# A change to a kernel

A Trainium2 kernel in raw Bass. Each change is traced through the code before it is run; then its result is given, and at the end why.

## The inputs

From the reference program:

~~~python
D_MODEL = 1024
BATCH = 1
SEQ = 512
DEPTH = 1
CHUNK = 64
POOL_WIDTH = 1024
POOL_WINDOWS = (2, 4, 8, 16)
POOL_GROUPS = len(POOL_WINDOWS)
POOL_GROUP_WIDTH = POOL_WIDTH // POOL_GROUPS
HGRN_WIDTH = 1024
HGRN_EXPAND = 128
HGRN_HEADS = HGRN_WIDTH // HGRN_EXPAND
HGRN_HEAD_V = HGRN_WIDTH // HGRN_HEADS
MIX_WIDTH = POOL_WIDTH + HGRN_WIDTH
IN_WIDTH = 2 * POOL_WIDTH + 4 * HGRN_WIDTH
EPS = 1e-6
GRID_W = 64
CTX_LEN = 256
D_MIX = D_MODEL
C_CONV = D_MIX // 2
CONV_K = 31
N_HEADS = 8
QK_NOPE = 64
QK_ROPE = 32
V_DIM = 64
Q_LORA = 384
KV_LORA = 256
D_FF = 2816
FFN_K = 3
Q_BLOCK = 128
ROPE_THETA = 10000.0
LN_EPS = 1e-5
ALPHA = (2 * DEPTH) ** 0.25
BETA = (8 * DEPTH) ** -0.25
D_IN = 2 * C_CONV + Q_LORA + KV_LORA + QK_ROPE
SOFTMAX_SCALE = (QK_NOPE + QK_ROPE) ** -0.5
_drawn_inputs = setup_inputs
def setup_inputs(seed=0):
    out = dict(first_inputs(seed))
    for name, value in second_inputs(seed + 1).items():
        if name != "x":
            out[name + "_2"] = value
    return out
def setup_inputs(seed=0):
    import zlib
    import numpy as np
    out = dict(_drawn_inputs(seed))
    spreads = {}
    factors = {'ada_b': 4.357,
     'pool_scale': 5.366,
     'hgrn_norm_w': 4.186,
     'norm_post_w': 3.524,
     'ctx_2': 7.958,
     'b_ada_2': 3.485,
     'conv_dw_b_2': 8.0,
     'conv_ln_g_2': 7.4,
     'conv_ln_b_2': 40.026,
     'q_norm_g_2': 8.0,
     'kv_norm_g_2': 8.0,
     'b_o_2': 5.389,
     'ln1_b_2': 2.683,
     'ffn_dw_b_2': 8.0,
     'b_down_2': 5.698,
     'ln2_b_2': 2.823}
    for name, (base, spread) in spreads.items():
        noise = np.random.default_rng([zlib.crc32(name.encode()), seed]).standard_normal(out[name].shape)
        drawn = base * np.exp(spread * noise) if base else spread * noise
        out[name] = __import__('jax').numpy.asarray(drawn.astype(out[name].dtype))
    for name, factor in factors.items():
        out[name] = (out[name] * factor).astype(out[name].dtype)
    return out
~~~

## The kernel

This version passes the check below. Parts that the changes do not touch are left out, as marked.

~~~python
import numpy as np
from contextlib import ExitStack
import concourse.bass as bass
from concourse import mybir
F32 = mybir.dt.float32
F32R = mybir.dt.float32r
U8 = mybir.dt.uint8
ALU = mybir.AluOpType
ACTF = mybir.ActivationFunctionType
AX = mybir.AxisListType
MUL, ADD, SUB = ALU.mult, ALU.add, ALU.subtract
S = 512
D = 1024
EPS1 = 1e-6
EPS2 = 1e-5
# ... lines 16 to 25 left out
def stream_layout():
# ... lines 27 to 34 left out
    first = [("a", "ada_w", j + b) for j in range(0, 8, 2) for b in (8, 0)]
# ... lines 36 to 59 left out
    def rows(name, *tiles):
        w(*[(name, 0, r0, 2, [(c, 512)]) for r0, c in tiles])
# ... lines 62 to 103 left out
class Op:
    def __init__(self, ins):
        self.ins = ins
    def then_inc(self, sem, *names, by=1):
        sem.n += by
        for name in names:
            if self.ins is None:
                assert name not in sem.at, name
                sem.at[name] = sem.n
            assert sem.at[name] == sem.n, name
        if self.ins is not None:
            self.ins.then_inc(sem.handle, by)
        return self
class Eng:
    def __init__(self, e):
        self.e, self.seen = e, {}
    def wait_ge(self, sem, name=None):
        if self.e is None:
            return
        if isinstance(sem, tuple):
            if name is not None:
                having = [z for z in sem if name in z.at]
                assert having, name
                for z in having:
                    self.wait_ge(z, name)
            return
        value = sem.n if name is None else sem.at[name]
        if self.seen.get(id(sem), 0) < value:
            self.e.wait_ge(sem.handle, value)
            self.seen[id(sem)] = value
# ... lines 134 to 141 left out
    def mm3(self, o, lh, ll, rh, rl, first, last, skip=False):
        self.mm(o, lh, rh, first, False, skip)
        self.mm(o, lh, rl, False, False, skip)
        return self.mm(o, ll, rh, False, last, skip)
    def tr(self, o, i, idn):
        return self.put(lambda e: e.transpose(o, i, idn))
    def act(self, o, i, f, bias=0.0, scale=1.0, acc=None):
        if acc is not None:
            return self.put(lambda e: e.activation(o, i, f, bias=bias, scale=scale, accum_out=acc))
        if f == ACTF.Copy:
            return self.put(lambda e: e.activation(o, i, f))
        return self.put(lambda e: e.activation(o, i, f, bias=bias, scale=scale))
    def copy(self, o, i):
        return self.act(o, i, ACTF.Copy)
    def tt(self, o, a, b, op):
        return self.put(lambda e: e.tensor_tensor(o, a, b, op))
    def ts(self, o, a, s1, s2, o1, o2=None):
        if s2 is None:
            return self.put(lambda e: e.tensor_scalar(o, a, s1, None, o1))
        return self.put(lambda e: e.tensor_scalar(o, a, s1, s2, o1, o2))
    def stt(self, o, a, s, b, o1, o2):
        return self.put(lambda e: e.scalar_tensor_tensor(out=o, in0=a, scalar=s, in1=b, op0=o1, op1=o2))
    def dot(self, o, a, b, op, acc, scale=1.0, init=0.0):
        return self.put(lambda e: e.tensor_tensor_reduce(out=o, in0=a, in1=b, scale=scale, scalar=init, op0=op, op1=ADD,
                                                         accum_out=acc))
# ... lines 167 to 191 left out
    def of(self, name):
        return self.bufs[self.no.get(name, 0)]
# ... lines 194 to 208 left out
NRAW, NW = 3, 4
# ... lines 210 to 217 left out
LATER_ADA = [n for n, it in enumerate(LAY) if it[0] == "a" and n not in FIRST_ADA]
B_POOL, B_OUT, B_IN2, B_O, B_UP, B_DOWN = 32, 54, 72, 100, 108, 152
# ... lines 220 to 239 left out
class Sems:
    def __init__(self, nc, ctx):
        def sem(name):
            return Sem(ctx.enter_context(nc.semaphore(name)))
        self.par, self.idn, self.msk, self.cs = sem("s_par"), sem("s_idn"), sem("s_msk"), sem("s_cs")
# ... lines 245 to 249 left out
        self.p_blk = sem("p_blk")
        self.p_sm = sem("p_sm")
        self.a_w, self.v_w = sem("a_w"), sem("v_w")
        self.a_ev, self.v_ev = sem("a_ev"), sem("v_ev")
# ... lines 254 to 256 left out
        self.a_s, self.v_s, self.g_s = sem("a_s"), sem("v_s"), sem("g_s")
        self.v_st, self.a_st = sem("v_st"), sem("a_st")
# ... lines 259 to 261 left out
def vars_of(sems):
    out = []
    for z in (sems.par, sems.idn, sems.msk, sems.cs, sems.x, sems.ctx, sems.crow, sems.out, sems.vec, sems.row, sems.raw, sems.early, sems.p_blk, sems.p_sm,
              sems.a_w, sems.v_w, sems.a_ev, sems.v_ev, sems.a_ax, sems.v_ax, sems.a_h, sems.v_h, sems.v_ada,
              sems.a_s, sems.v_s, sems.g_s, sems.v_st, sems.a_st, sems.g_acc, sems.g_cv, sems.v_cv, sems.a_cv):
# ... lines 267 to 272 left out
def build_in(nc, ctx, A, out, consts, masks):
    def sb(name, shape, dt=F32, c=ctx):
        return c.enter_context(nc.sbuf_tensor(name, shape, dt))
    S_ = Sems(nc, ctx)
    EV, AX = (S_.a_ev, S_.v_ev), (S_.a_ax, S_.v_ax, S_.v_s)
# ... lines 278 to 284 left out
    WH = [sb(f"WH{i}", [128, 1024], F32R) for i in range(NW)]
    WL = [sb(f"WL{i}", [128, 1024], F32R) for i in range(NW)]
    XL = sb("XL", [128, 8, S])
    DG = sb("DG", [128, 512])
    PTA = sb("PTA", [128, 1536])
    acts = ExitStack()
    HH = sb("HH", [128, 8, S], F32R, acts)
    HL = sb("HL", [128, 8, S], F32R, acts)
    PB = [ctx.enter_context(nc.psum_tensor(f"PB{i}", [128, 1024], F32)) for i in range(4)]
    bank = [PB[i // 2][:, (i % 2) * 512:(i % 2) * 512 + 512] for i in range(8)]
    main, aux = Banks(bank[0:4]), Banks(bank[4:8])
    COL, r = {}, 0
    for name, n in PARAMS:
        COL[name] = r
        r += n
    def col(name, j=0, n=1):
        return PC[:, COL[name] + j:COL[name] + j + n]
    px = [0]
    def newcols(n):
        a = px[0]
        px[0] += n
        assert px[0] <= 256
        return PX[:, a:a + n]
    M1, M2, MC = newcols(24), newcols(48), newcols(16)
    LB, LT, OML, BX = newcols(8), newcols(8), newcols(8), newcols(4)
# ... lines 310 to 315 stand in the diff
    c1 = ExitStack()
    DH = sb("DH", [128, 2, S], F32R, c1)
    DL = sb("DL", [128, 2, S], F32R, c1)
    UPA = sb("UPA", [128, 3 * (16 + S)], F32, c1)
    mp = ExitStack()
    EARLY = sb("EARLY", [128, NEARLY, 2048], F32, mp)
    mp.close()
    MPH = sb("MPH", [128, 8, S], F32R, c1)
    MPL = sb("MPL", [128, 8, S], F32R, c1)
    TOT = sb("TOT", [128, 512], F32, c1)
    FAC = sb("FAC", [128, 64], F32, c1)
    MK = sb("MK", [128, 7 * 128], U8, c1)
    CR2 = sb("CR2", [128, D], F32, c1)
    HB = sb("HB", [128, 10, S], F32, c1)
    GP = sb("GP", [128, 2, S], F32, c1)
    AT = sb("AT", [128, S], F32, c1)
    KDT = sb("KDT", [128, S], F32, c1)
    E0 = sb("E0", [128, S], F32, c1)
    Q0 = sb("Q0", [128, S], F32, c1)
    QM = [Q0[:, :], E0[:, :]]
# ... lines 336 to 346 left out
    XLT = XL[:, :, :].rearrange("p (i a) n -> p i (a n)", i=4)
# ... lines 348 to 353 left out
    VEC = nc.dram_tensor("vectors", [5, D], F32).ap()
# ... lines 355 to 357 left out
    XC = sb("XC", [128, 2, D], F32, c2)
# ... lines 359 to 387 left out
    GOR, BOR = VGF[:, 0:D], VGF[:, D:2 * D]
    c2.close()
    acts.close()
    ROWS5 = sb("ROWS5", [128, 8 * D])
    ROWS = {name: ROWS5[:, n * D:n * D + D] for n, name in enumerate(("g2", "bd", "ln1_g_2", "ln2_g_2", "ln2_b_2"))}
# ... lines 393 to 396 left out
    YG = [PTA[:, 512 * i:512 * i + 512] for i in range(3)] + [sb("YG3", [128, S], F32, c3)[:, :]]
# ... lines 398 to 403 left out
    LS, LQ = LC[:, 0:8], LC[:, 8:16]
    LM, LV, LR, LT2 = (LC[:, 16 + 4 * i:20 + 4 * i] for i in range(4))
# ... lines 406 to 411 left out
    def js(j):
        return slice(j * 128, (j + 1) * 128)
# ... lines 414 to 437 left out
        return (main.of(q), S_.a_ev) if q in main.no else (aux.of(q), S_.a_ax)
# ... lines 439 to 446 left out
    def conv_plan():
        plan, ends, left, last = {}, {}, {0: 0}, None
# ... lines 449 to 469 left out
    def sp_prog(e):
        sp = Eng(e)
        def fetch(n):
# ... lines 473 to 480 left out
            sp.dma(raw_of(n)[:, 0:size], src).then_inc(raw_sem(n), n, by=16)
        for i in range(2):
            sp.dma(XLT[:, 2 * i:2 * i + 2, :], xtok[:, 2 * i:2 * i + 2, :]).then_inc(S_.x[i], "x", by=16)
        item = {b: n for n, b in LAST_BLOCK.items()}
        to_x2, to_ctx = item[57] + 2, item[67]
        for n in range(len(LAY)):
            fetch(n)
            if n == to_x2:
                sp.wait_ge(S_.v_ax, ("dg", 7))
                sp.wait_ge(S_.v_h, ("mix", 3))
                for i in range(2):
                    sp.dma(XT2[:, 2 * i:2 * i + 2, :], xtok[:, 2 * i:2 * i + 2, :]).then_inc(S_.x[2 + i], "x2", by=16)
            if n == to_ctx:
                sp.wait_ge(S_.p_blk, B_OUT + 5)
                sp.wait_ge(S_.v_h, ("d", 0, 1))
                sp.dma(XC[:, :, :], csrc).then_inc(S_.ctx, "ctx", by=16)
        for i in range(4):
            for c in range(2):
                sp.wait_ge(S_.v_s, ("out", i, c))
                cs = slice(512 * c, 512 * c + 512)
                sp.dma(out[i * 128:(i + 1) * 128, cs], XLT[:, i, cs]).then_inc(S_.out, ("out", i, c), by=16)
# ... lines 502 to 546 left out
        for nb in range(4, 32):
# ... lines 548 to 607 left out
    def act_prog(e):
        a = Eng(e)
        def split(nb):
# ... lines 611 to 614 left out
            if nb >= NW:
                a.wait_ge(S_.p_blk, nb - NW)
            a.copy(WH[nb % NW][:, 0:size], raw_of(n)[:, at:at + size]).then_inc(S_.a_w, nb)
        def after(nb):
            split(nb + NW)
            a.wait_ge(S_.p_blk, nb)
        def hgrn(h, step):
            Vb, Kb, Bb, Qb, Gb = head_bufs(h)
            if step == -5:
                a.wait_ge(S_.p_sm, ("vt", h))
                a.copy(Vb, aux.of(("vt", h))).then_inc(S_.a_ax, ("vt", h))
            if -3 <= step < 3:
                l = step + 4
                half, blk = 1 << (l - 1), 1 << l
# ... lines 629 to 632 left out
                a.copy(Xv[:, :, 0:half], Kv[:, :, 0:half]).then_inc(S_.a_s, ("xk", h, l))
                a.wait_ge(S_.v_s, ("uq", h, l))
                a.copy(Xv[:, :, half:blk], Qv[:, :, half:blk]).then_inc(S_.a_s, ("xq", h, l))
            elif step == 7:
# ... lines 637 to 639 left out
                a.copy(KDT[:, :], aux.of(("kt", h))).then_inc(S_.a_ax, ("kt", h))
# ... lines 641 to 651 left out
        def gates(h):
            Vb, Kb, Bb, Qb, Gb = head_bufs(h)
            a.act(Kb, main.of(("z", h, 1)), ACTF.Sigmoid).then_inc(S_.a_ev, ("z", h, 1))
# ... lines 655 to 657 left out
            a.act(Kb, Kb, ACTF.Identity, bias=OML[:, h:h + 1], scale=LT[:, h:h + 1]).then_inc(S_.a_s, ("k", h))
# ... lines 659 to 729 left out
        def mix(kk, src, name, gate=None):
# ... lines 731 to 771 left out
        for p, nb in ((2, 36), (1, 42), (0, 48)):
# ... lines 773 to 784 left out
        def y_squares(i, h):
            hs = slice(512 * h, 512 * h + 512)
            a.wait_ge(S_.v_st, ("gy", i, h))
            a.wait_ge(S_.a_st)
            a.act(XR[3], y_bank(i, h), ACTF.Square, scale=2.0 ** -5, acc=FY2[:, 4 * h + i:4 * h + i + 1])\
                .then_inc(S_.a_ev if ("y", i, h) in main.no else S_.a_ax, ("y", i, h))
            a.act(Q0[:, :], XLT[:, i, hs], ACTF.Square, scale=2.0 ** -5, acc=FE[:, 4 * h + i:4 * h + i + 1])\
                .then_inc(S_.a_st, ("gy2", i, h))
        def h_tile(stage, k, c, bias, scale):
# ... lines 794 to 801 left out
            a.act(tscr(k, c), bk[:, 256 * (k % 2):256 * (k % 2) + 256], ACTF.Identity, bias=bias[:, k:k + 1],
                  scale=scale[:, k:k + 1]).then_inc(read, (stage, k, c), *[q] * (k % 2))
            a.wait_ge(read)
            a.copy(MH[:, k, cs], tscr(k, c)).then_inc(S_.a_h, (stage, k, c))
        def shifted(i):
            a.wait_ge(S_.v_s, ("r3", i // 2))
            a.wait_ge(S_.v_st, ("xg", i, 1))
            a.act(XLT[:, i, :], XLT[:, i, :], ACTF.Identity, bias=R3[:, i:i + 1], scale=R2[:, i:i + 1])\
                .then_inc(S_.a_s, ("u", i))
        def vectors_out(name, n, rows, dst, done):
            a.wait_ge(S_.p_sm, name)
            a.copy(rows[0:8, 0:128 * n], aux.of(name)[0:8, 0:128 * n]).then_inc(S_.a_ax, name)
            a.wait_ge(S_.a_ax, name)
            a.dma(dst.rearrange("n (j p) -> j n p", p=128), rows[0:8, 0:128 * n].rearrange("j (n p) -> j n p", p=128))\
                .then_inc(S_.vec, done, by=16)
        for nb in range(B_OUT, B_OUT + 14):
# ... lines 818 to 825 left out
            elif nb == B_OUT + 2:
                a.wait_ge(S_.vec, "g1")
                a.wait_ge(S_.p_sm, ("qs", 7))
                for c in range(2):
                    a.dma(G1R[c], VEC[0:1, 512 * c:512 * c + 512].partition_broadcast(128)).then_inc(S_.row, *["g1"] * c, by=16)
            elif nb in (B_OUT + 4, B_OUT + 5):
                pool_mix(0, nb - B_OUT - 4, nb)
            elif nb in (B_OUT + 6, B_OUT + 7):
# ... lines 834 to 838 left out
                a.wait_ge(S_.a_st)
                a.act(PTA[:, 0:D], XC[:, i, :], ACTF.Identity, scale=2.0 ** -10, acc=CST[:, i:i + 1]).then_inc(S_.a_st)
                a.wait_ge(S_.a_st)
                a.act(PTA[:, 0:D], XC[:, i, :], ACTF.Square, scale=2.0 ** -5, acc=CST[:, 2 + i:3 + i])\
                    .then_inc(S_.a_st, ("cst", i))
# ... lines 844 to 848 left out
            if nb in (B_OUT + 11, B_OUT + 12):
                for i in range(2):
                    a.wait_ge(S_.x[2 + i], "x2")
                for i in ((0, 1) if nb == B_OUT + 11 else (2, 3)):
                    a.wait_ge(S_.a_st)
                    a.act(PTA[:, 0:D], XT2[:, i, :], ACTF.Identity, scale=2.0 ** -10, acc=MX[:, i:i + 1])\
                        .then_inc(S_.a_st, ("mx", i))
        def ctx_tile(k):
# ... lines 857 to 859 left out
            if k == 0:
                a.wait_ge(S_.a_st)
# ... lines 862 to 866 left out
        def ctx_high(k):
            a.wait_ge(S_.a_ev if k < 6 else S_.a_ax, ("hctile", k))
            a.wait_ge(S_.p_blk, B_OUT + 13)
# ... lines 870 to 895 left out
        for k in range(8):
            h_tile("h2", k, 1, M2, SC1)
            if k == 3:
                a.wait_ge(S_.p_sm, "kvc")
                a.wait_ge(S_.v_s, ("x1", 3))
                a.copy(CKV[:, :, 0:NCTX], main.of("kvc")[:, :].rearrange("p (m n) -> p m n", m=2)).then_inc(S_.a_ev, "kvc")
        def glu(j, nb):
            a.wait_ge(S_.p_blk, nb + 1)
            a.wait_ge(S_.g_s, "vp")
            a.act(VP[:, j, 15:15 + S], main.of(("u2", j, 1)), ACTF.Sigmoid).then_inc(S_.a_ev, ("u2", j, 1))
        a.dma(CS[:, :], consts[:, 704:704 + NKEY]).then_inc(S_.cs, "cs", by=16)
        split(76)
        a.wait_ge(S_.p_blk, 74)
        a.copy(CKV[:, 0, NCTX:NKEY], main.of(("kv", 0))).then_inc(S_.a_ev, ("kv", 0))
        a.wait_ge(S_.a_ev)
        a.wait_ge(S_.v_h, ("h2", 7, 1))
        a.act(PTA[:, 0:NKEY], CKV[:, 0, :], ACTF.Square).then_inc(S_.a_s, ("kvq", 0))
# ... lines 913 to 916 left out
        a.copy(CKV[:, 1, NCTX:NKEY], main.of(("kv", 1))).then_inc(S_.a_ev, ("kv", 1))
        a.wait_ge(S_.a_ev)
        a.act(PTA[:, NKEY:2 * NKEY], CKV[:, 1, :], ACTF.Square).then_inc(S_.a_s, ("kvq", 1))
        split(80)
        def latent(m):
            split(77 + m + NW)
            a.wait_ge(S_.p_blk, 77 + m)
            a.copy(CQ[:, m, :], main.of(("cq", m))).then_inc(S_.a_ev, ("cq", m))
# ... lines 925 to 927 left out
            a.act(TMP[:, 512:1024] if m else TMP[:, 0:512], CQ[:, m, :], ACTF.Square).then_inc(S_.a_s, ("cqq", m))
# ... lines 929 to 939 left out
        for i in range(3):
            a.wait_ge(S_.p_blk, 76)
# ... lines 942 to 954 left out
        def key_high(h):
            for part, (lo, hi) in enumerate(((NCTX, NKEY), (0, NCTX))):
                a.wait_ge(S_.p_blk, KEY_BLOCK[h // 2])
# ... lines 958 to 962 left out
        def query_high(h):
            a.wait_ge(S_.v_ev, ("q", h))
# ... lines 965 to 967 left out
        def value_tiles(g, q):
            if q < 2:
                a.wait_ge(S_.p_sm, ("v", g, q))
            else:
                a.wait_ge(S_.p_blk, VALUE_BLOCK[g])
# ... lines 973 to 979 left out
        def maxima(h, j):
# ... lines 981 to 984 left out
            a.act(DGR[h % 2][:, js(j)], IDN[:, :], ACTF.Identity, scale=NM[:, c:c + 1]).then_inc(S_.a_s, ("dgr", h, j))
        def power_of(h, t):
# ... lines 987 to 990 left out
            a.act(PR[s % 3], main.of(("s", h, t)), ACTF.Exp, scale=SCALE).then_inc(S_.a_ev, ("s", h, t))
# ... lines 992 to 1000 left out
        def divisors(*pairs, between=None):
            for p in pairs:
                a.wait_ge(S_.a_ax, ("ov", 2 * p + 1))
                a.act(SU[p % 2], SU[p % 2], ACTF.Ln).then_inc(S_.a_s, ("sul", p))
            if between:
                between()
            for p in pairs:
                a.wait_ge(S_.a_s, ("sul", p))
                a.act(SU[p % 2], SU[p % 2], ACTF.Exp, scale=-1.0).then_inc(S_.a_s, ("su", p))
# ... lines 1010 to 1012 left out
        def conv_square(j):
            a.wait_ge(S_.v_cv, ("cv", j))
            a.act(VP[:, j, 0:512], CV[:, j, :], ACTF.Square).then_inc(S_.a_cv, ("sq", j))
        after(86)
        query_high(0)
        a.act(ONESR, IDN[:, :], ACTF.Identity, bias=1.0, scale=0.0).then_inc(S_.a_s, "onesr")
# ... lines 1019 to 1023 left out
        a.act(NM[:, 8:9], NPOW[:, 0:1], ACTF.Exp).then_inc(S_.a_s)
# ... lines 1025 to 1061 left out
        a.wait_ge(S_.vec, "g2")
        for n, row in enumerate((GOR, BOR)):
            a.dma(row, VEC[1 + n:2 + n, :].partition_broadcast(128)).then_inc(S_.row, *["o"] * n, by=16)
# ... lines 1065 to 1073 left out
        for j in range(4):
            a.wait_ge(S_.v_cv, ("cn", j))
            a.act(CV[:, j, :], CV[:, j, :], ACTF.Silu, bias=col("conv_ln_b_2", j), scale=col("conv_ln_g_2", j))\
# ... lines 1077 to 1079 left out
        def r_square(stage, i, h):
            a.wait_ge(S_.v_st, (stage, "r", i, h))
            a.wait_ge(S_.a_st)
            x = TMP[:, 512:1024] if stage == "o" else YG[3]
            a.act(x, XLT[:, i, 512 * h:512 * h + 512], ACTF.Square, scale=2.0 ** -5, acc=LQ[:, 4 * h + i:4 * h + i + 1])\
                .then_inc(S_.a_st, (stage, "q", i, h))
        for nb in range(B_O + 1, B_O + 4):
# ... lines 1087 to 1104 left out
        for j in range(22):
            ys = [YG[(2 * j + m) % 4] for m in range(2)]
            for m in range(2):
                nb = B_UP + 2 * j + m
                if nb >= B_UP + 3:
                    split(nb + NW)
                a.wait_ge(S_.p_blk, nb)
                if j < 2:
                    a.wait_ge(S_.v_h, ("h3", 7, 1))
                else:
                    a.wait_ge(*((S_.v_s, ("gv", j - 2)) if m else (S_.v_h, ("f", j - 2))))
                a.act(ys[m], main.of(("up", j, m)), ACTF.Identity, bias=col("ffn_dw_b_2", 22 * m + j),
                      scale=tap(1, 22 * m + j)).then_inc(S_.a_s, ("up", j, m))
            a.wait_ge(S_.v_ev, ("up", j, 0))
            a.act(ys[0], ys[0], ACTF.Silu).then_inc(S_.a_s, ("gs", j))
            a.wait_ge(S_.v_s, ("gv", j))
            a.copy(AH[:, j, :], ys[0]).then_inc(S_.a_h, ("f", j))
        a.wait_ge(S_.p_blk, B_DOWN - 1)
        for n, (name, row) in enumerate(ROWS.items()):
            src = VEC[3 + n:4 + n, :] if n < 2 else A["rows"][0:1, (3 + n - 2) * D:(4 + n - 2) * D]
            a.dma(row, src.partition_broadcast(128)).then_inc(S_.row, *["f"] * (n == 4), by=16)
        for nb in range(B_DOWN, len(BLOCKS) - NW):
            split(nb + NW)
# ... lines 1128 to 1135 stand in the diff
            if nb >= len(BLOCKS):
                return
            n, at, size = BLOCKS[nb]
            v.wait_ge(S_.a_w, nb)
            i = nb % NW
            v.tt(WL[i][:, 0:size], raw_of(n)[:, at:at + size], WH[i][:, 0:size].bitcast(F32), SUB).then_inc(S_.v_w, nb)
        def after(nb):
            split(nb + NW)
            v.wait_ge(S_.p_blk, nb)
        def dot(n, i, vec):
            _, name, j = LAY[n]
            w = raw_of(n)[:, D * i:D * i + D]
            dst, bias = (M1, "ada_b") if name == "ada_w" else (MC if vec == "cc" else M2, "b_ada_2")
            v.wait_ge(raw_sem(n), n)
            v.wait_ge(S_.a_s, "c" if vec == "c" else "c2")
            if vec == "cc":
                v.wait_ge(S_.v_ada)
            last = (i, vec) == dots_of(n)[-1]
            v.put(lambda e: e.tensor_tensor_reduce(
                out=PROD if vec == "cc" else w, in0=w, in1=ROW[vec], scale=1.0, scalar=col(bias, j + i), op0=MUL, op1=ADD,
                accum_out=dst[:, j + i:j + i + 1])).then_inc(S_.v_ada, (name, j + i, vec), *[("item", n)] * last)
        def dots(nb, t):
            for what in DOTS.get((nb, t), ()):
                dot(*what)
        def diag(dst, cols, n, name):
            for j in range(n):
                op = v.ts(dst[:, js(j)], IDN[:, :], cols[:, j:j + 1], None, MUL)
            op.then_inc(S_.v_s, ("diag", name))
        def lo(dst, src, hi, ready, name):
            v.wait_ge(S_.a_h, ready)
# ... lines 1166 to 1169 left out
        for i in (1, 3):
# ... lines 1171 to 1173 left out
            v.dot(NORM2[2], XLT[:, i, :], XLT[:, i, :], MUL, sct(0)[:, i:i + 1], scale=1.0 / D).then_inc(S_.v_s, ("xsq", i))
        v.wait_ge(S_.a_s, ("xsq", 2))
        v.wait_ge(S_.v_s, ("xsq", 3))
        v.ts(sct(0)[:, 8:12], sct(0)[:, 0:4], EPS1, None, ADD).then_inc(S_.v_s, "xv")
# ... lines 1178 to 1180 left out
        def first_dots(p, shift):
            for n in FIRST_ADA:
                if LAY[n][2] == 2 * p + 8 * (1 - shift):
                    for i, vec in dots_of(n):
                        dot(n, i, vec)
        def scales(p):
            ks = slice(2 * p, 2 * p + 2)
            v.wait_ge(S_.v_ada, ("ada_w", 2 * p + 9, "c"))
            v.wait_ge(S_.v_ada, ("ada_w", 2 * p + 1, "c"))
            v.stt(A1[:, ks], M1[:, 8 + 2 * p:10 + 2 * p], 1.0, col("norm_pre_w", 2 * p, 2), ADD, MUL)\
# ... lines 1191 to 1216 left out
        def hgrn(h, step):
            Vb, Kb, Bb, Qb, Gb = head_bufs(h)
            Qm = QM[h % 2]
            def up(l):
                half, blk = 1 << (l - 2), 1 << (l - 1)
# ... lines 1222 to 1230 left out
                v.tt(Kv[:, :, 0:half], Kv[:, :, 0:half], f[:, :, 1:2].broadcast_to([128, n, half]), MUL).then_inc(S_.v_s, ("uk", h, l))
# ... lines 1232 to 1234 left out
            def sc(l):
                half, blk = (0, 128) if l == 0 else (1 << (l - 1), 1 << l)
# ... lines 1237 to 1274 left out
            elif step == 14:
                v.wait_ge(S_.a_ax, ("o", h))
                v.ts(sct(h % 2)[:, 0:4], sct(h % 2)[:, 8:12], 1.0 / 128, EPS1, MUL, ADD).then_inc(S_.v_s, ("st", h))
# ... lines 1278 to 1295 left out
        v.ts(OML, LB, -1.0, 1.0, MUL, ADD).then_inc(S_.v_s, "lb")
        first = LATER_ADA[0]
# ... lines 1298 to 1315 left out
        def tail(p, m):
# ... lines 1317 to 1320 left out
            v.stt(src[:, 16:], src[:, 16:], 1.0 / wd, UP[0][:, 16:], MUL, SUB).then_inc(S_.v_s, ("pd", p, m))
            lo(DL[:, m, :], src[:, 16:], DH[:, m, :], ("d", p, m), ("d", p, m))
        def pool_mix(p, m, nb):
            v.wait_ge(S_.p_blk, nb)
# ... lines 1325 to 1327 left out
            bks, sem = (main, S_.v_ev) if p else (aux, S_.v_ax)
            v.stt(x, bks.of(("pm", p, m)), col("pool_scale", kk), x, MUL, MUL).then_inc(sem, ("pm", p, m))
# ... lines 1330 to 1340 left out
        for nb in range(32, 36):
# ... lines 1342 to 1345 left out
        for p, nb in ((2, 36), (1, 42), (0, 48)):
# ... lines 1347 to 1360 left out
        def tile_done(name, i, h, first, second):
            if h and i < 3:
                v.wait_ge(S_.p_sm, (name, i))
            else:
                v.wait_ge(S_.p_blk, second if h else first)
        def gated(i, h):
# ... lines 1367 to 1375 left out
            v.dot(XLT[:, i, hs], y_bank(i, h), G1R[h], MUL, FGY[:, col_]).then_inc(S_.v_st, ("gy", i, h))
            v.wait_ge(S_.v_st, ("gy", i, h))
            v.dot(E0[:, :], XLT[:, i, hs], XT2[:, i, hs], MUL, FXG[:, col_], scale=1.0 / D).then_inc(S_.v_st, ("xg", i, h))
        for nb in range(B_OUT, B_OUT + 14):
# ... lines 1380 to 1389 left out
            elif nb == B_OUT + 7:
                v.wait_ge(S_.a_st, ("cst", 1))
                v.tt(CST[:, 4:6], CST[:, 0:2], CST[:, 0:2], MUL).then_inc(S_.v_s)
                v.wait_ge(S_.v_s)
                v.stt(CST[:, 2:4], CST[:, 2:4], EPS2, CST[:, 4:6], ADD, SUB).then_inc(S_.v_s, "cv4")
                v.wait_ge(S_.g_s, "cpow")
                v.stt(CST[:, 6:8], CST[:, 0:2], -1.0, CST[:, 4:6], MUL, MUL).then_inc(S_.v_s, "cm")
            elif nb == B_OUT + 8:
# ... lines 1398 to 1401 left out
                v.stt(BD, col("ln1_b_2", 0, 8), ALPHA, BD, MUL, ADD).then_inc(S_.v_s, "bd")
                v.ts(SC1, M2[:, 8:16], 1.0, None, ADD)
                v.ts(SC2, M2[:, 32:40], 1.0, None, ADD)
                v.ts(SC1C, MC[:, 8:16], 1.0, None, ADD).then_inc(S_.v_s, "sc")
            if nb in (B_OUT + 11, B_OUT + 12):
                for i in ((0, 1) if nb == B_OUT + 11 else (2, 3)):
                    v.wait_ge(S_.v_st)
                    v.dot(XSQ2, XT2[:, i, :], XT2[:, i, :], MUL, BX[:, i:i + 1], scale=1.0 / D).then_inc(S_.v_st, ("bx", i))
# ... lines 1410 to 1413 left out
        def before_power(c):
            cs, cs2 = slice(2 * c, 2 * c + 2), slice(4 + 2 * c, 6 + 2 * c)
            v.wait_ge(S_.a_st, ("gy2", 2 * c + 1, 1))
            v.stt(VY[:, cs], FY2[:, cs], EPS1, FY2[:, cs2], ADD, ADD).then_inc(S_.v_s, ("vy", c))
            v.wait_ge(S_.v_st, ("xg", 2 * c + 1, 1))
# ... lines 1419 to 1421 left out
        def before_second(c):
# ... lines 1423 to 1425 left out
            v.wait_ge(S_.a_st, ("mx", 3))
            v.wait_ge(S_.v_st, ("bx", 3))
# ... lines 1428 to 1432 left out
            v.stt(ex, md, 2.0, ex, MUL, ADD).then_inc(S_.v_s)
# ... lines 1434 to 1437 left out
            v.stt(ex, ex, EPS2, bx, ADD, ADD).then_inc(S_.v_s)
            v.wait_ge(S_.v_s)
            v.tt(ex, ex, sq, SUB).then_inc(S_.v_s, ("ex", c))
        def after_second(c):
# ... lines 1442 to 1444 left out
            v.stt(R3[:, cs], MM[:, cs], -1.0, RR[:, cs], MUL, MUL).then_inc(S_.v_s, ("r3", c))
        def x1(i):
            v.wait_ge(S_.a_s, ("u", i))
            v.stt(XLT[:, i, :], XT2[:, i, :], RR[:, i:i + 1], XLT[:, i, :], MUL, ADD).then_inc(S_.v_s, ("x1", i))
# ... lines 1449 to 1481 left out
        def conv(place):
            for j, k in CONV[place]:
                if k == 0:
                    if j == 3:
                        v.wait_ge(S_.vec, "g2")
                    v.wait_ge(S_.v_ev, ("u2", j, 0))
# ... lines 1488 to 1492 left out
        def glu(j, nb):
            v.wait_ge(S_.a_ev, ("u2", j, 1))
            v.wait_ge(S_.p_blk, nb)
            v.tt(VP[:, j, 15:15 + S], VP[:, j, 15:15 + S], main.of(("u2", j, 0)), MUL).then_inc(S_.v_ev, ("u2", j, 0))
        def roped(part):
            lo_, hi = ((NCTX, NKEY), (0, NCTX))[part]
            n, z = hi - lo_, main.of(("kr", part))
            v.wait_ge(S_.p_blk, 76)
            v.wait_ge(S_.cs, "cs")
            v.tt(TMPQ[64:96, 0:n], z[96:128, 0:n], CS[96:128, lo_:hi], MUL)
            v.tt(KR[64:96, lo_:hi], z[64:96, 0:n], CS[64:96, lo_:hi], MUL).then_inc(S_.v_ev, ("kr", part))
            v.wait_ge(S_.v_ev, ("kr", part))
# ... lines 1505 to 1519 left out
        v.ts(RS[:, 0:6], aux.of("rk")[:, 0:6], 1.0 / 256, EPS2, MUL, ADD).then_inc(S_.v_ax, "rk")
# ... lines 1521 to 1544 left out
        for i in range(3):
            v.wait_ge(S_.a_h, ("kr", i))
            v.tt(KL[i][64:128, :], KR[64:128, :], KH[i][64:128, :].bitcast(F32), SUB).then_inc(S_.v_h, ("kr", i))
            if i == 0:
                v.wait_ge(S_.p_sm, "rq")
                v.ts(sct(0)[:, 0:4], aux.of("rq")[:, 0:4], 1.0 / 384, EPS2, MUL, ADD).then_inc(S_.v_ax, "rq")
# ... lines 1551 to 1574 left out
        def query(h):
            v.wait_ge(S_.p_blk, QUERY_BLOCK[h])
            if h:
                v.wait_ge(S_.v_h, ("q", h - 1))
            v.tt(TMPQ[:, :], main.of(("q", h)), CS[:, NCTX:NKEY], MUL).then_inc(S_.v_ev, ("q", h))
        def query_low(h):
            lo(QL[h % 3], TMPQ[:, :], QH[h % 3], ("q", h), ("q", h))
        def key_low(h):
            v.wait_ge(S_.a_h, ("k", h))
            for part, (lo_, hi) in enumerate(((NCTX, NKEY), (0, NCTX))):
                z = main.of(("k", h // 2, part))[64 * (h % 2):64 * (h % 2) + 64, 0:hi - lo_]
                v.tt(KL[h % 3][0:64, lo_:hi], z, KH[h % 3][0:64, lo_:hi].bitcast(F32), SUB)\
                    .then_inc(S_.v_ev, *[("k", h // 2, part)] * (h % 2), *[("kl", h)] * part)
# ... lines 1588 to 1643 left out
        v.ts(cv_, st[:, 4:8], 1.0 / 512, EPS2, MUL, ADD).then_inc(S_.v_ax, "cvs")
# ... lines 1645 to 1651 left out
        v.stt(cq_, cm, -1.0, cr, MUL, MUL).then_inc(S_.v_s)
# ... lines 1653 to 1655 left out
        for j in range(4):
            v.wait_ge(S_.p_sm, "cvd1")
            v.tt(CV[:, j, :], CV[:, j, :], aux.of("cvd1"), MUL).then_inc(S_.v_cv)
            v.wait_ge(S_.p_sm, "cvd2")
            v.wait_ge(S_.v_cv)
            v.tt(CV[:, j, :], CV[:, j, :], aux.of("cvd2"), ADD).then_inc(S_.v_cv, ("cn", j))
# ... lines 1662 to 1667 left out
        v.ts(CNT[:, 0:1], CNT[:, 0:1], 1.0, None, MUL).then_inc(S_.v_ax, "cvd1", "cvd2")
        def residual(stage, i, h, z, gate, x):
            hs = slice(512 * h, 512 * h + 512)
            done = S_.v_ax if h == (stage == "o") else S_.v_ev
            v.wait_ge(S_.v_st)
            v.tt(x, z, gate[:, hs], MUL).then_inc(done, (stage + "y", i, h))
            v.wait_ge(done, (stage + "y", i, h))
            v.dot(XLT[:, i, hs], XLT[:, i, hs], x, ADD, LS[:, 4 * h + i:4 * h + i + 1])\
                .then_inc(S_.v_st, (stage, "r", i, h))
        def ln_cols(stage, lo_, hi):
            cs, cs2 = slice(lo_, hi), slice(4 + lo_, 4 + hi)
            m, var, q = (z[:, cs] for z in (LM, LV, LT2))
            v.wait_ge(S_.v_st, (stage, "r", hi - 1, 1))
            v.tt(m, LS[:, cs], LS[:, cs2], ADD).then_inc(S_.v_s)
            v.wait_ge(S_.v_s)
            v.ts(m, m, 1.0 / D, None, MUL).then_inc(S_.v_s)
            v.wait_ge(S_.v_s)
            v.tt(q, m, m, MUL)
            v.wait_ge(S_.a_st, (stage, "q", hi - 1, 1))
            v.stt(var, LQ[:, cs], EPS2, LQ[:, cs2], ADD, ADD).then_inc(S_.v_s, (stage, "m", lo_))
            v.wait_ge(S_.v_s)
            v.tt(var, var, q, SUB).then_inc(S_.v_s, (stage, "v", lo_))
        def ln_apply(lo_, hi):
            cs = slice(lo_, hi)
            v.wait_ge(S_.g_s, ("o", "pow", lo_))
            v.stt(LT2[:, cs], LM[:, cs], -1.0, LR[:, cs], MUL, MUL).then_inc(S_.v_s)
            v.wait_ge(S_.v_s)
            for i in range(lo_, hi):
                v.ts(XLT[:, i, :], XLT[:, i, :], LR[:, i:i + 1], LT2[:, i:i + 1], MUL, ADD).then_inc(S_.v_s, ("x2", i))
        v.wait_ge(S_.row, "o")
        for i in range(4):
            v.stt(XLT[:, i, :], XLT[:, i, :], ALPHA, BOR, MUL, ADD).then_inc(S_.v_st)
# ... lines 1700 to 1703 left out
        for nb in range(B_O + 1, B_O + 4):
# ... lines 1705 to 1712 left out
        ln_cols("o", 0, 2)
# ... lines 1714 to 1720 left out
        ln_cols("o", 2, 4)
# ... lines 1722 to 1727 left out
        for k in range(8):
            h_low("h3", k, 1)
        for i in range(3):
            split(B_UP + i + NW)
        for j in range(22):
            ys = [YG[(2 * j + m) % 4] for m in range(2)]
            for m in range(2):
                nb = B_UP + 2 * j + m
                if nb >= B_UP + 3:
                    split(nb + NW)
                y, z = ys[m], main.of(("up", j, m))
                v.wait_ge(S_.a_s, ("up", j, m))
                v.stt(y[:, 1:S], z[:, 0:S - 1], tap(0, 22 * m + j), y[:, 1:S], MUL, ADD).then_inc(S_.v_s, ("dw", j, m))
                v.wait_ge(S_.v_s, ("dw", j, m))
                v.stt(y[:, 0:S - 1], z[:, 1:S], tap(2, 22 * m + j), y[:, 0:S - 1], MUL, ADD)\
                    .then_inc(S_.v_ev, ("up", j, m))
            v.wait_ge(S_.a_s, ("gs", j))
            v.wait_ge(S_.v_ev, ("up", j, 1))
            v.tt(ys[0], ys[0], ys[1], MUL).then_inc(S_.v_s, ("gv", j))
            lo(AL[:, j, :], ys[0], AH[:, j, :], ("f", j), ("f", j))
# ... lines 1748 to 1758 stand in the diff
                cs = slice(512 * c, 512 * c + 512)
                v.wait_ge(S_.g_s, ("f", "pow", g0))
                v.wait_ge(S_.v_s, ("fg", i, c))
                v.stt(XLT[:, i, cs], XLT[:, i, cs], LR[:, i:i + 1], row_of["ln2_b_2"][:, cs], MUL, ADD)\
                    .then_inc(S_.v_s, ("out", i, c))
        row_of = ROWS
        for nb in range(B_DOWN, len(BLOCKS) - NW):
            split(nb + NW)
            if B_DOWN + 2 <= nb < B_DOWN + 6:
                i = nb - B_DOWN - 2
                v.wait_ge(S_.row, "f")
                v.stt(XLT[:, i, :], XLT[:, i, :], ALPHA, row_of["ln1_g_2"], MUL, MUL).then_inc(S_.v_st)
                v.wait_ge(S_.v_st)
                v.tt(XLT[:, i, :], XLT[:, i, :], row_of["bd"], ADD).then_inc(S_.v_st)
            if nb == B_DOWN + 12:
                v.wait_ge(S_.v_h, ("f", 21))
                for i in range(4):
                    f_residual(i, 0)
        f_residual(0, 1)
        f_residual(1, 1)
        ln_cols("f", 0, 2)
        f_out(0, 0)
        f_out(1, 0)
# ... lines 1782 to 1789 stand in the diff
        def take(name, at=None):
            bk = main.take(name, at)
            if main.before(name) is not None:
                pe.wait_ge(EV, main.before(name))
            return bk
        def take_aux(name, at=None):
            bk = aux.take(name, at)
            if aux.before(name) is not None:
                pe.wait_ge(AX, aux.before(name))
            return bk
        def sums(bk, src, n, c, first=None, last=True, skip=False):
            for j in range(n):
                op = pe.mm(bk[:, c + j:c + j + 1], src[:, js(j)], ONES[:, 0:1],
                           True if first is None else first and j == 0, last, skip)
            return op
        def spread(name, src, n, ready, bk=None):
            bk = take_aux(name) if bk is None else bk
            pe.wait_ge(S_.v_s, ("diag", ready))
            pe.mm(bk[:, 0:128 * n], ONES[:, :], src[:, 0:128 * n], True, True).then_inc(S_.p_sm, name)
        def tiles(bk, nb, xh, xl, ks, nk, tick=None, first=True, last=True, ready=None, sem=None, w=128, part=None,
                  order=None):
            wh, wl = WH[nb % NW], WL[nb % NW]
            pe.wait_ge(S_.v_w, nb)
            for i, k in enumerate(order or range(nk)):
                if ready:
                    pe.wait_ge(sem or S_.v_h, ready(k))
                op = pe.mm3(bk, wh[:, k * w:(k + 1) * w], wl[:, k * w:(k + 1) * w], xh(k), xl(k),
                            first and i == 0, last and i == nk - 1)
                if i == nk - 1:
                    if part is None:
                        op.then_inc(S_.p_blk, nb)
# ... lines 1821 to 1830 left out
        def x_tile(k):
            bk = take_aux(("xh", k), k % 4)
            pe.wait_ge(S_.v_s, ("diag", "xd"))
            for i in range(4):
                op = pe.mm(bk[:, js(i)], XLT[:, i, js(k)], DG[:, js(i)], True, True)
            op.then_inc(S_.p_sm, ("xh", k))
        zs = [take(("z", 0, b)) for b in range(4)]
        def first_tile(b, k):
            wh, wl = WH[b], WL[b]
            pe.wait_ge(S_.v_w, b)
            pe.wait_ge(S_.v_h, ("h", k))
            op = pe.mm3(zs[b], wh[:, js(k)], wl[:, js(k)], hh(k), hl(k), k == 0, k == 7)
            if k == 7:
                op.then_inc(S_.p_blk, b)
# ... lines 1845 to 1862 left out
        def hgrn(h, step):
            Vb, Kb, Bb, Qb, Gb = head_bufs(h)
            def sc(bk, l, at, n):
                half, blk = (0, 64) if l == 0 else (1 << (l - 1), 1 << l)
                k, q = (Kb, Qb) if l == 0 else (EW[l - 1], EW[l - 1])
                for c in range(8):
                    cs, rs = slice(64 * c, 64 * c + 64), slice(64 * (c % 2), 64 * (c % 2) + 64)
                    op = pe.mm(bk[rs, at + n * c:at + n * c + n], k[:, cs],
                               q[:, cs].rearrange("p (n b) -> p n b", b=blk)[:, :, half:blk], True, True)
                return op
            if step == -6:
                bk = take_aux(("vt", h))
                pe.wait_ge(S_.a_ev, ("z", h, 0))
                for j in range(4):
                    op = pe.tr(bk[:, js(j)], Vb[:, js(j)], IDN[:, :])
# ... lines 1878 to 1930 left out
        def pool_mix(p, m, nb):
            tiles(take(("pm", p, m)) if p else take_aux(("pm", p, m)), nb, lambda k: DH[:, k, :], lambda k: DL[:, k, :], (), 2,
                  ready=lambda k: ("d", p, k))
# ... lines 1934 to 1942 left out
        for p, nb in ((2, 36), (1, 42), (0, 48)):
# ... lines 1944 to 1949 left out
        def rows(bks, nb, xs, first, last, which=range(4), done=True):
            wh, wl = WH[nb % NW], WL[nb % NW]
            pe.wait_ge(S_.v_w, nb)
            for q, (xh, xl, ready) in enumerate(xs):
                cs = slice(512 * q, 512 * q + 512)
                pe.wait_ge(*ready)
                for i in which:
                    op = pe.mm3(bks[i], xh[:, js(i)], xl[:, js(i)], wh[:, cs], wl[:, cs], first and q == 0, last and q == 1)
            if done:
                op.then_inc(S_.p_blk, nb)
            return op
        def by_token(bks, blocks, name, alone=False, turn=None, early=()):
            for i in range(4):
                for n, (nb, xs) in enumerate(blocks):
                    if turn and i == 3 and n == 3:
                        turn()
                    if n == 0 and i in early:
                        continue
                    op = rows(bks, nb, xs, alone and n == 0, n == 3, (i,), i == (2 if early and n == 0 else 3))
                if i < 3:
                    op.then_inc(S_.p_sm, (name, i))
# ... lines 1971 to 1976 left out
        ys = [take(("y", i, 0)) for i in range(3)] + [take_aux(("y", 3, 0))]
# ... lines 1978 to 1987 left out
        ys = [take(("y", 0, 1))] + [take_aux(("y", i, 1), (at + 4 - i) % 4) for i in (1, 2, 3)]
# ... lines 1989 to 2000 left out
        def turn_tiles(stage, c, src, ready, banks):
            for q, at in banks.items():
                name = stage + "t", q, c
                bk = take(name) if at is None else take_aux(name, at)
                for k in (2 * q, 2 * q + 1):
                    for n in range(2):
                        i = 2 * c + n
                        pe.wait_ge(S_.v_s, (ready, i))
                        op = pe.tr(bk[:, 256 * (k % 2) + 128 * n:256 * (k % 2) + 128 * n + 128], src[:, i, js(k)], IDN[:, :])
                op.then_inc(S_.p_sm, (stage + "t", q, c))
        def halves(first, names, stage, turn):
            bks = [take(name) for name in names]
            for c in range(2):
                cs = slice(256 * c, 256 * c + 256)
                for k in range(8):
                    pe.wait_ge(S_.v_h, (stage, k, c))
                    for n, bk in enumerate(bks):
# ... lines 2018 to 2021 left out
                        if c and k == 7:
                            op.then_inc(S_.p_blk, nb)
# ... lines 2024 to 2063 left out
        for nb in range(82, 86):
            tiles(take(("u2", (nb - 78) // 2, nb % 2)), nb, hh, hl, (), 8)
        def query(h, at=None):
            tiles(take(("q", h), at), QUERY_BLOCK[h], lambda k: CH[:, k, :], lambda k: CL[:, k, :], (), 3,
                  ready=lambda k: ("cq", k))
# ... lines 2069 to 2073 left out
        def value_tiles(g, q, at=None):
            nb = VALUE_BLOCK[g]
            wh, wl = WH[nb % NW], WL[nb % NW]
# ... lines 2077 to 2085 left out
            else:
                op.then_inc(S_.p_blk, nb)
        def maxima(h, j):
            b = 2 * (j % 2) if h == 0 else 0
            z = [take_aux(("mx", h, j), b), take_aux(("mx2", h, j), b + 1)]
# ... lines 2091 to 2093 left out
            pe.mm(z[0], QH[h % 3][:, js(j)], KH[h % 3][:, 0:512], True, True)
            pe.mm(z[1][:, 0:256], QH[h % 3][:, js(j)], KH[h % 3][:, 512:NKEY], True, True).then_inc(S_.p_sm, ("mx", h, j))
        def scores(h, t):
            bk = take(("s", h, t), t % 2)
            pe.wait_ge(S_.v_h, ("q", h))
            pe.wait_ge(S_.v_ev, ("kl", h))
            pe.wait_ge(S_.v_h, ("kr", 2))
            pe.mm3(bk, KH[h % 3][:, js(t)], KL[h % 3][:, js(t)], QH[h % 3], QL[h % 3], True, False)
# ... lines 2102 to 2104 left out
        def values(h, t):
            bk = take_aux(("ov", h), 2 + h % 2) if t == 0 else aux.of(("ov", h))
# ... lines 2107 to 2140 left out
        def conv_sums():
            bk = take_aux("cvs", 0)
# ... lines 2143 to 2150 left out
        ys = [take(("oy", i, 0), i) for i in range(4)]
        ys2 = {}
        for n, k in enumerate((4, 6, 0, 2)):
            if n == 1:
                rows(ys, B_O + n, merged(k), False, False, (0, 1), False)
                spread("cvd1", VP[:, 2, :], 4, "cvd1", take_aux("cvd1", 0))
                spread("cvd2", VP[:, 3, :], 4, "cvd2", take_aux("cvd2", 2))
            rows(ys, B_O + n, merged(k), n == 0, n == 3, (2, 3) if n == 1 else range(4))
            if n == 0:
                conv_sums()
                for i in (3, 1):
                    ys2[i] = take_aux(("oy", i, 1), i)
                    rows(ys2, B_O + 4, merged(4), True, False, (i,), False)
        for i in (0, 2):
            ys2[i] = take_aux(("oy", i, 1), i)
        by_token(ys2, [(B_O + 4 + n, merged(k)) for n, k in enumerate((4, 6, 0, 2))], "oy", True,
                 lambda: turn_tiles("h3", 0, XLT, "x2", {0: 0, 1: 1, 2: 2, 3: None}), (1, 3))
        halves(B_UP, [("up", 0, 0), ("up", 0, 1), ("up", 1, 0)], "h3",
               lambda: turn_tiles("h3", 1, XLT, "x2", {0: 3, 1: 1, 2: 2, 3: 0}))
        for i in range(3, 44):
            tiles(take(("up", i // 2, i % 2)), B_UP + i, hh, hl, (), 8)
        def ffn(k):
            return [(AH[:, j, :], AL[:, j, :], (S_.v_h, ("f", j))) for j in (k, k + 1)]
        ys = [take_aux(("fy", i, 0), i) for i in range(4)]
        for n in range(11):
            rows(ys, B_DOWN + n, ffn(2 * n), n == 0, n == 10)
# ... lines 2177 to 2183 stand in the diff
        sem.n = 0
    main.again()
    aux.again()
    blk = ctx.enter_context(nc.Block())
    @blk.sync
    def _(e):
        sp_prog(e)
    @blk.gpsimd
    def _(e):
        pool_prog(e)
    @blk.scalar
    def _(e):
        act_prog(e)
    @blk.tensor
    def _(e):
        pe_prog(e)
    @blk.vector
    def _(e):
        dve_prog(e)
def shape_constants():
    f = np.float32
# ... lines 2205 to 2225 left out
def host_layout(np, inputs):
# ... lines 2227 to 2231 left out
    for it in stream_layout():
# ... lines 2233 to 2238 left out
        for name, at, r0, nk, sets in blocks:
            a = np.asarray(inputs[name])
            a = a[at[0]][at[1]] if isinstance(at, tuple) else a[at]
            rows = a[r0 * 128:(r0 + nk) * 128]
            if r0 + nk > a.shape[0] // 128:
                rows = np.concatenate([rows, a[:(r0 + nk) * 128 - a.shape[0]]], axis=0)
            b = np.concatenate([rows[:, c:c + n] for c, n in sets], axis=1)
            views.append(b.reshape(nk, 128, -1).transpose(1, 0, 2).reshape(128, -1))
        parts.append(np.concatenate(views, axis=1).reshape(-1))
    return {
        "params": np.concatenate(cols, axis=1),
        "rows": np.concatenate([np.tile(np.asarray(inputs[n]).reshape(1, D), (128, 1))
# ... lines 2251 to 2255 left out
def kernel(**inputs):
# ... lines 2257 to 2268 left out
    out = nc.dram_tensor("out_0", (S, D), _mybir.dt.float32, kind="ExternalOutput").ap()
# ... lines 2270 to 2272 left out
~~~

## The check

Each version is built for the chip and then run in the instruction-level simulator with its race detector on. The run must end, and the outputs must be finite and agree with the reference within bounds. A version can fail by a data race, a semaphore race, a deadlock, NaN or inf, wrong values, a read of memory that it has not written, or a refusal by the build. The simulator fills memory that was never written with NaN and refuses most reads of bytes that still belong to an earlier tile.

## Change 1, to the kernel above

~~~diff
--- before.py
+++ after.py
@@ -310,6 +310,7 @@
     A1, G1, BG, BD, LC = newcols(8), newcols(8), newcols(8), newcols(8), newcols(32)
     SC1, SC2, SC1C, A2, B2 = newcols(8), newcols(8), newcols(8), newcols(8), newcols(8)
     CST, CNT, NM = newcols(8), newcols(16), newcols(12)
+    LAST = MC[:, 0:8]
     RS = SCT[:, 16:32]
     def sct(i):
         return SCT[:, 16 * i:16 * i + 16]
@@ -1128,8 +1129,13 @@
             if nb == B_DOWN + 12:
                 for i in range(4):
                     r_square("f", i, 0)
-        for i in range(4):
+        for i in range(3):
             r_square("f", i, 1)
+        for c in range(2):
+            cs = slice(512 + 256 * c, 768 + 256 * c)
+            a.wait_ge(S_.v_st, ("f", "r3", c))
+            a.wait_ge(S_.a_st)
+            a.act(YG[3][:, 0:256], XLT[:, 3, cs], ACTF.Square, scale=2.0 ** -5, acc=LAST[:, 4 + c:5 + c]).then_inc(S_.a_st, ("f", "q3", c))
     def dve_prog(e):
         v = Eng(e)
         def split(nb):
@@ -1748,11 +1754,36 @@
         def f_residual(i, h):
             tile_done("fy", i, h, B_DOWN + 10, B_DOWN + 21)
             residual("f", i, h, (main if h else aux).of(("fy", i, h)), row_of["g2"], YG[0])
+        def last_tile():
+            zs, gate = main.of(("fy", 3, 1)), row_of["g2"]
+            for c in range(2):
+                cs, zc = slice(512 + 256 * c, 768 + 256 * c), slice(256 * c, 256 * c + 256)
+                x = YG[c][:, 0:256]
+                v.wait_ge(*((S_.p_blk, B_DOWN + 21) if c else (S_.p_sm, ("fy3", 0))))
+                v.wait_ge(S_.v_st)
+                v.tt(x, zs[:, zc], gate[:, cs], MUL).then_inc(S_.v_ev, *[("fy", 3, 1)] * c)
+                v.wait_ge(S_.v_ev)
+                v.dot(XLT[:, 3, cs], XLT[:, 3, cs], x, ADD, LAST[:, c:c + 1]).then_inc(S_.v_st, ("f", "r3", c))
+                if c == 0:
+                    v.wait_ge(S_.v_st, ("f", "r3", 0))
+                    v.tt(LAST[:, 2:3], LS[:, 3:4], LAST[:, 0:1], ADD).then_inc(S_.v_s)
+                    v.wait_ge(S_.a_st, ("f", "q3", 0))
+                    v.stt(LAST[:, 6:7], LQ[:, 3:4], EPS2, LAST[:, 4:5], ADD, ADD).then_inc(S_.v_s)
+            v.wait_ge(S_.v_st, ("f", "r3", 1))
+            v.wait_ge(S_.v_s)
+            v.ts(LM[:, 3:4], LAST[:, 1:2], LAST[:, 2:3], 1.0 / D, ADD, MUL).then_inc(S_.v_s, ("f", "m", 3))
+            v.wait_ge(S_.v_s, ("f", "m", 3))
+            v.stt(LAST[:, 3:4], LM[:, 3:4], -1.0, LM[:, 3:4], MUL, MUL).then_inc(S_.v_s)
+            v.wait_ge(S_.v_s)
+            v.tt(LAST[:, 3:4], LAST[:, 3:4], LAST[:, 6:7], ADD).then_inc(S_.v_s)
+            v.wait_ge(S_.a_st, ("f", "q3", 1))
+            v.wait_ge(S_.v_s)
+            v.tt(LV[:, 3:4], LAST[:, 3:4], LAST[:, 5:6], ADD).then_inc(S_.v_s, ("f", "v", 3))
         def f_out(i, g0):
             for c in range(2):
                 cs = slice(512 * c, 512 * c + 512)
                 v.wait_ge(S_.v_s, ("f", "m", g0))
-                v.wait_ge(S_.a_st, ("f", "q", i, 1))
+                v.wait_ge(S_.a_st, ("f", "q3", 1) if i == 3 else ("f", "q", i, 1))
                 v.stt(XLT[:, i, cs], XLT[:, i, cs], LM[:, i:i + 1], row_of["ln2_g_2"][:, cs], SUB, MUL)\
                     .then_inc(S_.v_s, ("fg", i, c))
             for c in range(2):
@@ -1782,8 +1813,7 @@
         f_residual(2, 1)
         ln_cols("f", 2, 3)
         f_out(2, 2)
-        f_residual(3, 1)
-        ln_cols("f", 3, 4)
+        last_tile()
         f_out(3, 3)
     def pe_prog(e):
         pe = Eng(e)
@@ -2177,7 +2207,21 @@
         ys = [take(("fy", i, 1)) for i in range(4)]
         for n in range(7):
             rows(ys, B_DOWN + 11 + n, ffn(2 * n), n == 0, False)
-        by_token(ys, [(B_DOWN + 18 + n, ffn(14 + 2 * n)) for n in range(4)], "fy")
+        last = [(B_DOWN + 18 + n, ffn(14 + 2 * n)) for n in range(4)]
+        for i in range(3):
+            for nb, xs in last:
+                op = rows(ys, nb, xs, False, nb == B_DOWN + 21, (i,), False)
+            op.then_inc(S_.p_sm, ("fy", i))
+        for c in range(2):
+            for nb, xs in last:
+                wh, wl = WH[nb % NW], WL[nb % NW]
+                for q, (xh, xl, ready) in enumerate(xs):
+                    cs = slice(512 * q + 256 * c, 512 * q + 256 * c + 256)
+                    op = pe.mm3(ys[3][:, 256 * c:256 * c + 256], xh[:, js(3)], xl[:, js(3)], wh[:, cs], wl[:, cs], False,
+                                c == 1 and nb == B_DOWN + 21 and q == 1)
+            if c == 0:
+                op.then_inc(S_.p_sm, ("fy3", 0))
+        op.then_inc(S_.p_blk, *range(B_DOWN + 18, B_DOWN + 22), by=4)
     for prog in (pe_prog, dve_prog, act_prog, pool_prog, sp_prog):
         prog(None)
     for sem in S_.every:
~~~

### Trace

1. The diff, hunk by hunk.
 - `LAST = MC[:, 0:8]`: a second name for eight PX columns, SBUF fp32.
 - ACT tail: `r_square("f", i, 1)` now covers i = 0..2. Two new squares over `XLT[:, 3, 512:768]` and `768:1024` go to `YG[3][:, 0:256]`, with accumulators `LAST[:, 4:6]` and semaphores v_st and a_st.
 - DVE: new `last_tile()`, touching main bank ("fy",3,1), `YG[0]`, `YG[1]`, LAST, LS, LQ, LM, LV, and p_sm, p_blk, v_ev, v_st, v_s, a_st.
 - `f_out`: for i = 3 the wait becomes ("f","q3",1).
 - DVE tail: `f_residual(3, 1)` and `ln_cols("f", 3, 4)` become `last_tile()`.
 - PE: `by_token` is written out. Tiles 0..2 go whole; tile 3 goes in two column halves. p_sm gains ("fy3",0), and p_blk rises by 4 at once.

2. Are the LAST columns free? MC is written by the `dot` calls with vec "cc", and its scale half feeds `SC1C` at B_OUT + 8. All of that serves the context tiles, before B_UP. The tail runs after block 173's predecessors, and DVE and ACT have exchanged many waits since. Writers under the new name: column 0 and 1 by the dots, 2 by `v.tt`, 3 by `v.stt` and then `v.tt`, 4 and 5 by ACT, 6 by `v.stt`. Each read follows its writer: column 2 reads column 0 after `("f", "r3", 0)`, and column 6 reads column 4 after `("f", "q3", 0)`. No column is read early.

3. The arithmetic. `LS[:, 3:4]` and `LQ[:, 3:4]` are the h = 0 half of tile 3 (4*0+3). The mean is (LAST1 + (LS3 + LAST0))/D. The variance is -m*m + (LQ3 + EPS2 + q0) + q1, where each q carries scale 2^-5 squared, which is 1/1024. This equals the old `LQ + EPS2 + LQ2 - m*m`. Values agree.

4. Same-engine hazards on DVE. `v.wait_ge(S_.v_st)` precedes each write of x, so the dot of `f_residual(2, 1)` has finished reading `YG[0]`. `YG[1]` was last used at j = 20 (40 % 4 = 0, 41 % 4 = 1), long before. `v.wait_ge(S_.v_ev)` stands between the product and the dot. `LAST[:, 3:4]` is written, waited on through v_s, updated, waited on again, then read. LM is read only after ("f","m",3). These waits meet the warning that DRAIN does not make a read-after-write safe.

5. ACT against DVE on XLT. ACT's c = 0 square reads columns 512:768 while DVE's c = 1 dot writes 768:1024, which are disjoint. `f_out(3, 3)` writes columns 0:512 and 512:1024 only after `("f", "q3", 1)`, the last ACT read. ACT's second write of `YG[3]` waits on a_st in full. Closed.

6. Semaphore bookkeeping. Before the last group p_blk stands below ("B_DOWN+18"). Formerly i = 3 added one for each of four blocks; now one increment of 4 names all four with the final value. A waiter on 170, 171 or 172 would be delayed, but `split` for the last block 173 waits on 173 - 4 = 169, so none of the printed splits uses them. `tile_done` for i < 3 in the second half uses ("fy",i), still issued for 0, 1 and 2. `last_tile` waits B_DOWN + 21 = 173, the full value. The dry run stores `sem.at[name] = sem.n` after adding 4, and the real run asserts the same number. No cycle arises: PE waits for nothing new, and each new ACT square waits only for the dot that DVE issues before it waits for that square.

7. Is an increment of 4 on a matmul legal? The Trainium skill's constraints page says compute semaphores increment by 1. Whether the builder enforces that is not shown, so a small risk of refusal stays open. One increment takes the value from its old level straight to the end, so no waiter sees an ambiguous value.

8. Pool's pow for group 3 waits in lines left out. ("f","v",3) is still produced with `LV[:, 3:4]`, and ("f","m",3) too.

9. The accumulation in bank ("fy",3,1). Blocks 163..169 run over all 512 columns, with first at n = 0. The halves then add with first False: c = 0 in columns 0:256, c = 1 in columns 256:512, so no `first_mm` clears anything. Weight columns are 512q + 256c to +256, matching the halves. For each half, four blocks times two q times three products make 24 matmuls. The last flag comes only with c = 1, and the PSUM page says that flag has no effect on hardware. Sums are right.

10. Who touches that bank between the halves? PE issues `op.then_inc(S_.p_sm, ("fy3", 0))` on the 24th matmul and goes directly to the c = 1 loop, with no wait in it. DVE, c = 0: `v.wait_ge(... (S_.p_sm, ("fy3", 0)))`, then `v.tt(x, zs[:, zc], gate[:, cs], MUL)` with zc = 0:256. Suspicion: do a PE write and a DVE read meet in one bank? `zs` is `main.of(("fy", 3, 1))`, a single 512-column fp32 slice, 2 KiB, exactly one bank. The matmul output covers 128 partitions, and so does the read, so all four quadrants coincide.

11. Can timing separate them? At c = 0 the tt starts as soon as ("fy3",0) lands, provided v_st is caught up. PE then still has 24 matmuls of 256 columns, each about 109 ns warm, over 2 µs in all. The tt of 256 elements lasts a few hundred ns. If DVE is late with tiles 1 and 2 it may miss the window, but no wait guarantees that. `f_residual(2, 1)`, its `ln_cols` and `f_out(2, 2)` precede `last_tile` on DVE; their six 512-column passes and small operations take several µs after ("fy",2), while tile 3's two halves take about 5 µs. Overlap is therefore possible and unordered, though not fixed by the code.

12. Does the disjointness of columns save it? The PSUM page says any two engines on one bank and quadrant at once raise `PSUM_COLLISION`, disjoint columns included, and that guarding goes by bank and quadrant, not by address. The older code kept that rule here: tile 3 was read only after `B_DOWN + 21`, when PE had finished with the bank. At c = 1 the read waits for 173, so only the c = 0 read is exposed.

13. Weighing. Values, column reuse, waits and semaphore names hold. The fault is the c = 0 PSUM read: nothing orders it against the c = 1 matmuls in the same bank. The increment of 4 is a lesser doubt about the build. The forecast is a PSUM bank conflict, with residual room for a pass if the checker compares only bytes or if DVE arrives late.

Verdict before the run: it fails with a data race (chance of passing: 42 in 100).

### Result

The version failed with a data race.

~~~text
PsumBankConflict: PSUM bank conflict (core 0): DVE READ(PB0) and the earlier PE WRITE(PB0) both use PSUM bank 0, partitions 0-31, and nothing orders them: the earlier instruction is PE instruction #5268 and engine DVE is only synchronized with PE instructions through #5244.
Prior Instruction I-8124 :  PE Matmult out=[dt.float32@PB0_set+256:[[1024, 128], [1, 256]]] in=[dt.float32r@WH1_set+768:[[1024, 128], [1, 256]], dt.float32r@AL_set+11136:[[11264, 128], [1, 128]]] start_tensor_calc=False stop_tensor_calc=True tile_size=(128, 128) tile_position=(0, 0)  update:S[p_blk]+=4
Current Instruction I-10540 : DVE TensorTensor wait:S[p_sm]>=253 out=[dt.float32@PTA_set:[[1536, 128], [1, 256]]] in=[dt.float32@PB0_set:[[1024, 128], [1, 256]], dt.float32@ROWS5_set+512:[[8192, 128], [1, 256]]] op=AluOpType.mult  update:S[v_ev]++1
~~~

## Trying a fix

Steps 10 and 12 found this: bank 0 of `PB0` is ("fy", 3, 1); PE #5268 is the last c = 1 matmul, `PB0_set+256`, and DVE's c = 0 product, admitted by p_sm >= 253, knows PE only through #5244. Each half needs its own bank.

~~~diff
--- before.py
+++ after.py
@@ -1756,11 +1756,11 @@
             residual("f", i, h, (main if h else aux).of(("fy", i, h)), row_of["g2"], YG[0])
         def last_tile():
-            zs, gate = main.of(("fy", 3, 1)), row_of["g2"]
+            zs, gate = (main.of(("fy", 3, 1)), aux.of("fy3b")), row_of["g2"]
             for c in range(2):
-                cs, zc = slice(512 + 256 * c, 768 + 256 * c), slice(256 * c, 256 * c + 256)
+                cs = slice(512 + 256 * c, 768 + 256 * c)
                 x = YG[c][:, 0:256]
                 v.wait_ge(*((S_.p_blk, B_DOWN + 21) if c else (S_.p_sm, ("fy3", 0))))
                 v.wait_ge(S_.v_st)
-                v.tt(x, zs[:, zc], gate[:, cs], MUL).then_inc(S_.v_ev, *[("fy", 3, 1)] * c)
+                v.tt(x, zs[c][:, 0:256], gate[:, cs], MUL).then_inc(S_.v_ev, *[("fy", 3, 1)] * c)
                 v.wait_ge(S_.v_ev)
                 v.dot(XLT[:, 3, cs], XLT[:, 3, cs], x, ADD, LAST[:, c:c + 1]).then_inc(S_.v_st, ("f", "r3", c))
@@ -1802,5 +1802,5 @@
                 v.wait_ge(S_.v_st)
                 v.tt(XLT[:, i, :], XLT[:, i, :], row_of["bd"], ADD).then_inc(S_.v_st)
-            if nb == B_DOWN + 12:
+            if nb == B_DOWN + 10:
                 v.wait_ge(S_.v_h, ("f", 21))
                 for i in range(4):
@@ -2206,6 +2206,18 @@
             rows(ys, B_DOWN + n, ffn(2 * n), n == 0, n == 10)
         ys = [take(("fy", i, 1)) for i in range(4)]
+        zs = [ys[3], take_aux("fy3b", 0)]
+        def half_rows(nb, xs, c):
+            wh, wl = WH[nb % NW], WL[nb % NW]
+            for q, (xh, xl, ready) in enumerate(xs):
+                cs = slice(512 * q + 256 * c, 512 * q + 256 * c + 256)
+                op = pe.mm3(zs[c][:, 0:256], xh[:, js(3)], xl[:, js(3)], wh[:, cs], wl[:, cs],
+                            nb == B_DOWN + 11 and q == 0, nb == B_DOWN + 21 and q == 1)
+            return op
         for n in range(7):
-            rows(ys, B_DOWN + 11 + n, ffn(2 * n), n == 0, False)
+            nb = B_DOWN + 11 + n
+            rows(ys, nb, ffn(2 * n), n == 0, False, range(3), False)
+            for c in range(2):
+                op = half_rows(nb, ffn(2 * n), c)
+            op.then_inc(S_.p_blk, nb)
         last = [(B_DOWN + 18 + n, ffn(14 + 2 * n)) for n in range(4)]
         for i in range(3):
@@ -2215,9 +2227,5 @@
         for c in range(2):
             for nb, xs in last:
-                wh, wl = WH[nb % NW], WL[nb % NW]
-                for q, (xh, xl, ready) in enumerate(xs):
-                    cs = slice(512 * q + 256 * c, 512 * q + 256 * c + 256)
-                    op = pe.mm3(ys[3][:, 256 * c:256 * c + 256], xh[:, js(3)], xl[:, js(3)], wh[:, cs], wl[:, cs], False,
-                                c == 1 and nb == B_DOWN + 21 and q == 1)
+                op = half_rows(nb, xs, c)
             if c == 0:
                 op.then_inc(S_.p_sm, ("fy3", 0))
~~~

After ("fy3", 0) PE writes only the auxiliary bank, so the early read meets no matmul. That bank must be free before block B_DOWN + 11. The first-half residuals therefore move to B_DOWN + 10, ahead of `split(B_DOWN + 15)`, which needs B_DOWN + 11 and would otherwise close a cycle. Each half keeps a complete group from first to last. The remaining risks are the unprinted bank bookkeeping and a later fault in the tail. Chance of passing: 84 in 100.

The patched version passed the check.

The run confirms that the conflict is gone and that the moved residuals and the increment of 4 pass; the patched version was not run on a chip. The patch cures the fault and keeps the early half read. It gives up some freedom: `take_aux("fy3b", 0)` stands ahead of all rows of block `B_DOWN + 11`, tiles 0 to 2 included, so PE waits there for DVE's ("fy", 0, 0) read. That slot needs only `f_residual(0, 0)` early; the patch moves all four, and no run tested leaving the other three at `B_DOWN + 12`.

## Why change 1 failed

The deciding rule is on the PSUM page of the Trainium skill: access is guarded by bank × quadrant, so disjoint columns do not help. Before the change, DVE read tile 3 only after `B_DOWN + 21`, PE's last write to that bank.

A chip is exposed too: the page reports `PSUM_COLLISION` and mostly wrong read data when the accesses overlap, disjoint columns included. Whether these two overlap in time was not run.

The trace in hindsight. Steps 10 and 12 decided it.

Step 13 is false where it leaves room for a pass "if the checker compares only bytes or if DVE arrives late". The checker flagged columns 0:256 against 256:512, and its ground is that "nothing orders them", not arrival time.

Step 7's doubt is settled for this build: the message prints `update:S[p_blk]+=4`, so the increment of 4 was accepted, and the patched version keeps it and passes.

Step 11's "several µs" for the DVE work ahead of `last_tile` was a guess. Step 8 rested on left-out lines.

To carry over. When a change splits a matmul output into column halves so that another engine can read the first half early, check whether both halves lie in the same PSUM bank and quadrant; if they do, a semaphore must order the read against PE's writes of the other half, as before this change, where the read waits for PE's last write to that bank. Otherwise the halves need separate banks or quadrants.
